# A change to a kernel

A Trainium2 kernel in Tile. Each change is traced through the code before it is run; then its result is given, and at the end why.

## The inputs

From the reference program:

~~~python
D_MODEL = 2048
BATCH = 1
SEQ = 512
DEPTH = 2
HEAD_DIM = 128
RET_HEADS = 6
RET_W = RET_HEADS * HEAD_DIM
RET_CHUNK = 128
DIFF_HEADS = 4
DIFF_QK = HEAD_DIM // 2
DIFF_W = DIFF_HEADS * HEAD_DIM
Q_BLOCK = 128
LRU_W = 768
LRU_BLOCKS = 8
LRU_BW = LRU_W // LRU_BLOCKS
CONV_W = 4
LRU_C = 8.0
D_MIX = RET_W + DIFF_W + LRU_W
SPLIT_SIZES = (RET_W, RET_W, RET_W, RET_W,
               DIFF_W, DIFF_W, DIFF_W, DIFF_W,
               LRU_W, LRU_W)
D_IN = sum(SPLIT_SIZES)
ROPE_THETA = 10000.0
EPS = 1e-6
kernel_name = "hybrid_retention_diffattn_rglru_block"
_drawn_inputs = setup_inputs
def setup_inputs(seed: int = 0) -> dict:
    key = jax.random.key(seed)
    ks = jax.random.split(key, 20)
    f32 = jnp.float32
    x = jax.random.normal(ks[0], (BATCH, SEQ, D_MODEL), f32)
    positions = jnp.broadcast_to(jnp.arange(SEQ, dtype=jnp.int32), (BATCH, SEQ))
    pre_norm_g = 1.0 + 0.05 * jax.random.normal(ks[1], (DEPTH, D_MODEL), f32)
    w_in = jax.random.normal(ks[2], (DEPTH, D_MODEL, D_IN), f32) * (D_MODEL ** -0.5)
    diff_lambda_q1 = 0.1 * jax.random.normal(ks[3], (DEPTH, DIFF_QK), f32)
    diff_lambda_k1 = 0.1 * jax.random.normal(ks[4], (DEPTH, DIFF_QK), f32)
    diff_lambda_q2 = 0.1 * jax.random.normal(ks[5], (DEPTH, DIFF_QK), f32)
    diff_lambda_k2 = 0.1 * jax.random.normal(ks[6], (DEPTH, DIFF_QK), f32)
    diff_subln_g = 1.0 + 0.05 * jax.random.normal(ks[7], (DEPTH, HEAD_DIM), f32)
    lru_conv_w = jax.random.normal(ks[8], (DEPTH, CONV_W, LRU_W), f32) * (CONV_W ** -0.5)
    lru_conv_b = 0.01 * jax.random.normal(ks[9], (DEPTH, LRU_W), f32)
    lru_wa = jax.random.normal(ks[10], (DEPTH, LRU_BLOCKS, LRU_BW, LRU_BW), f32) * (LRU_BW ** -0.5)
    lru_ba = 0.01 * jax.random.normal(ks[11], (DEPTH, LRU_W), f32)
    lru_wx = jax.random.normal(ks[12], (DEPTH, LRU_BLOCKS, LRU_BW, LRU_BW), f32) * (LRU_BW ** -0.5)
    lru_bx = 0.01 * jax.random.normal(ks[13], (DEPTH, LRU_W), f32)
    u = jax.random.uniform(ks[14], (DEPTH, LRU_W), f32, minval=0.9, maxval=0.999)
    s = u ** (1.0 / LRU_C)
    lru_lambda = jnp.log(s) - jnp.log1p(-s)
    w_out = jax.random.normal(ks[15], (DEPTH, D_MIX, D_MODEL), f32) * (D_MIX ** -0.5)
    post_norm_g = 1.0 + 0.05 * jax.random.normal(ks[16], (DEPTH, D_MODEL), f32)
    return {"x": x, "positions": positions, "pre_norm_g": pre_norm_g, "w_in": w_in,
            "diff_lambda_q1": diff_lambda_q1, "diff_lambda_k1": diff_lambda_k1,
            "diff_lambda_q2": diff_lambda_q2, "diff_lambda_k2": diff_lambda_k2,
            "diff_subln_g": diff_subln_g, "lru_conv_w": lru_conv_w, "lru_conv_b": lru_conv_b,
            "lru_wa": lru_wa, "lru_ba": lru_ba, "lru_wx": lru_wx, "lru_bx": lru_bx,
            "lru_lambda": lru_lambda, "w_out": w_out, "post_norm_g": post_norm_g}
def setup_inputs(seed=0):
    import zlib
    import numpy as np
    out = dict(_drawn_inputs(seed))
    spreads = {}
    factors = {'lru_ba': 49.682, 'lru_bx': 29.224}
    for name, (base, spread) in spreads.items():
        noise = np.random.default_rng([zlib.crc32(name.encode()), seed]).standard_normal(out[name].shape)
        drawn = base * np.exp(spread * noise) if base else spread * noise
        out[name] = __import__('jax').numpy.asarray(drawn.astype(out[name].dtype))
    for name, factor in factors.items():
        out[name] = (out[name] * factor).astype(out[name].dtype)
    return out
~~~

## The kernel

This version passes the check below.

~~~python
import math
from collections import deque
from itertools import chain
from contextlib import ExitStack
from fractions import Fraction
import numpy as np
import concourse.bass as bass
import concourse.tile as tile
from concourse import mybir
from concourse._compat import with_exitstack
F32 = mybir.dt.float32
F32R = mybir.dt.float32r
I32 = mybir.dt.int32
BF16 = mybir.dt.bfloat16
AF = mybir.ActivationFunctionType
ALU = mybir.AluOpType
AX = mybir.AxisListType
PSUM = bass.MemoryType.PSUM
DRAM = bass.MemoryType.DRAM
P = 128
DM = 2048
S = 512
DEPTH = 2
NK = DM // P
NT = S // P
D_IN = 6656
D_MIX = 2048
RET_H = 6
DIFF_H = 4
LRU_W = 768
LRU_T = LRU_W // P
BW = 96
EPS = 1e-6
NU = 77
WBUFS = 3
NWARM = 12
C_RQ, C_RV, C_RG, C_DQ, C_DK, C_DV, C_DG, C_LX = 0, 1536, 2304, 3072, 3584, 4096, 4608, 5120
PP_G, PP_CW, PP_CB, PP_BA, PP_BX, PP_LAM, PP_SUB, PP_SB, PP_N = 0, 16, 40, 46, 52, 58, 64, 65, 69
CP_INV, CP_SGN, CP_KW, CP_KD, CP_G1, CP_G2, CP_N = 0, 1, 2, 8, 14, 20, 26
CM_ID, CM_RET, CM_DIFF, CM_N = 0, 128, 256, 768
_INV_RET = [
    1065353216, 1063071321, 1061099790, 1059396409, 1057924709, 1056341746, 1054144565, 1052246229,
    1050606087, 1049189025, 1047353397, 1045237791, 1043409929, 1041830679, 1040466226, 1038387316,
    1036350251, 1034590252, 1033069632, 1031712886, 1029442674, 1027481237, 1025786578, 1024322413,
    1022704600, 1020518671, 1018630055, 1016998312, 1015588504, 1013719326, 1011614550, 1009796049,
    1008224885, 1006867417, 1004756202, 1002729568, 1000978578, 999465745, 998072996, 995814407,
    993863012, 992177030, 990720361, 989067887, 986893149, 985014201, 983390812, 981988222,
    980085658, 977991660, 976182470, 974619350, 973268833, 971125476, 969109218, 967367195,
    965862107, 964433539, 962186513, 960245111, 958567761, 957118550, 955431585, 953267991,
]
_INV_DIFF = [
    1065353216, 1061157137, 1058010522, 1054337179, 1050798235, 1047712803, 1043732615, 1040747895,
    1036831949, 1033475085, 1030116802, 1026341397, 1023510243, 1019364175, 1016180025, 1012562930,
    1008981770, 1005959600, 1001931932, 998911607, 995049016, 991652109, 988353832, 984533390,
    981668463, 977573004, 974350870, 970790693, 967166816, 964208661, 960132947, 957076594,
]
def _pieces(scale, bits, count):
    rest = Fraction(62831853071795864769252867665590057683943387987502, 10 ** 49) * scale
    unit = Fraction(2) ** int(rest).bit_length()
    out = []
    for _ in range(count):
        unit /= 2 ** bits
        q = rest // unit * unit
        rest -= q
        out.append(float(q))
    return out
class Pass:
    def __init__(self, form, wsrc, kts, banks, act, evac, defer=False):
        self.form, self.wsrc, self.kts = form, wsrc, kts
        self.banks, self.act, self.evac, self.defer = banks, act, evac, defer
@with_exitstack
def tile_hybrid_trunk(ctx, tc, x, xt, pos, ppar, lamqk, w_in, gw, w_out, postg, cp, cm, out):
    nc = tc.nc
    V, A, G, T = nc.vector, nc.scalar, nc.gpsimd, nc.tensor
    ctx.enter_context(tc.manual_schedule(engines={mybir.EngineType.SP}))
    const = ctx.enter_context(tc.tile_pool(name="const", bufs=1))
    up = ctx.enter_context(tc.tile_pool(name="up", bufs=NU))
    wp = ctx.enter_context(tc.tile_pool(name="wp", bufs=WBUFS))
    tp = ctx.enter_context(tc.tile_pool(name="tp", bufs=8))
    pb = ctx.enter_context(tc.tile_pool(name="pb", bufs=4, space=PSUM))
    pm = ctx.enter_context(tc.tile_pool(name="pm", bufs=3, space=PSUM))
    pa = ctx.enter_context(tc.tile_pool(name="pa", bufs=1, space=PSUM))
    dp = ctx.enter_context(tc.tile_pool(name="dp", bufs=1, space=DRAM))
    uid = [0]
    def nm(s):
        uid[0] += 1
        return f"{s}_{uid[0]}"
    def U(s, dt=F32):
        return up.tile([P, S], dt, tag="u", name=nm(s))
    def tiny(s, n):
        t = tp.tile([P, 32], F32, tag="tiny", name=nm(s))
        return t[:, :n]
    def SM(s):
        return pm.tile([P, S], F32, tag="sm", name=nm(s))
    x2 = x.rearrange("b s d -> (b s) d")
    out2 = out.rearrange("b s d -> (b s) d")
    xs = dp.tile([S, DM], F32, name="xs")
    cmt = const.tile([P, CM_N], F32, name="cmt")
    cpt = const.tile([P, CP_N], F32, name="cpt")
    ident = cmt[:, CM_ID:CM_ID + P]
    mret = cmt[:, CM_RET:CM_RET + P]
    pp = []
    for l in range(DEPTH):
        pp.append(const.tile([P, PP_N], F32, name=f"pp{l}"))
    nc.scalar.dma_start(pp[0], ppar[0])
    nc.gpsimd.dma_start(cmt[:, :256], cm[:, :256])
    mhalf = const.tile([P, 8], F32, name="mhalf")
    G.memset(mhalf, -0.5)
    ones = const.tile([P, 1], F32, name="ones")
    G.memset(ones, 1.0)
    passes = []
    chunk_list = []
    chunk_tiles = {}
    loaded = [0]
    def load_chunk(i):
        p, c = chunk_list[i]
        raw = wp.tile([P, 2, S], F32, tag="raw", name=nm("raw"))
        hi = wp.tile([P, 2, S], F32R, tag="whi", name=nm("whi"))
        lo = wp.tile([P, 2, S], F32R, tag="wlo", name=nm("wlo"))
        src = p.wsrc[c].rearrange("p (k c) -> p k c", k=2)
        for a, b in (((0, 1), (1, 2)) if i == 0 else ((0, 2),)):
            if i == 0:
                load_xt(a)
            nc.sync.dma_start(raw[:, a:b, :], src[:, a:b, :])
            A.copy(hi[:, a:b, :], raw[:, a:b, :])
            V.tensor_tensor(lo[:, a:b, :], raw[:, a:b, :], hi[:, a:b, :], op=ALU.subtract)
        chunk_tiles[i] = (hi, lo)
    def ensure(i):
        while loaded[0] <= min(i, len(chunk_list) - 1):
            load_chunk(loaded[0])
            loaded[0] += 1
    side = deque()
    def pump(n=1):
        for _ in range(n):
            for g in list(side)[:2]:
                try:
                    next(g)
                except StopIteration:
                    side.remove(g)
    def drain():
        while side:
            pump()
    cbase = [0]
    def run_pass(p):
        nb = len(p.banks)
        ps = {b: pb.tile([P, S], F32, tag="big", name=nm("big")) for b in p.banks}
        nch = len(p.kts) // 2
        base = cbase[0]
        cbase[0] += nch
        cnt = {b: 0 for b in p.banks}
        total = len(p.kts) * 3
        def mm(c, b):
            hi, lo = chunk_tiles[base + c]
            for kk in range(2):
                ah, al = p.act[p.kts[2 * c + kk]]
                for wt, at in ((hi, ah), (hi, al), (lo, ah)):
                    if p.form == "A":
                        lhsT, rhs = wt[:, kk, b * P:(b + 1) * P], at
                    else:
                        lhsT, rhs = at[:, b * P:(b + 1) * P], wt[:, kk, :]
                    T.matmul(ps[b], lhsT=lhsT, rhs=rhs, start=(cnt[b] == 0), stop=(cnt[b] == total - 1))
                    cnt[b] += 1
            if cnt[b] == total:
                p.evac(b, ps[b])
        order = []
        rest = 0
        if p.defer:
            order += [(c, b) for c in range(2) for b in p.banks[:2]]
            order += [(c, b) for b in p.banks[2:] for c in range(2)]
            rest = 2
        tail = nch - (2 if nb == 4 else 3)
        for c in range(rest, tail):
            order += [(c, b) for b in p.banks]
        for b in p.banks:
            order += [(c, b) for c in range(tail, nch)]
        for n, (c, b) in enumerate(order):
            ensure(base + max(c, n // nb) + 2)
            mm(c, b)
            if n % 2 == 1:
                pump()
        for c in range(nch):
            del chunk_tiles[base + c]
    cos_r = const.tile([P, S], F32, name="cos_r")
    sin_r = const.tile([P, S], F32, name="sin_r")
    cos_d = const.tile([P, S], F32, name="cos_d")
    sin_d = const.tile([P, S], F32, name="sin_d")
    magic = 12582912.0
    def tables():
        pi_ = U("posi", I32)
        nc.gpsimd.dma_start(pi_, pos.rearrange("b s -> (b s)").partition_broadcast(P))
        nc.gpsimd.dma_start(cpt, cp)
        nc.gpsimd.dma_start(cmt[:, 256:], cm[:, 256:])
        nc.gpsimd.dma_start(pp[1], ppar[1])
        r = U("ang")
        V.tensor_copy(r, pi_)
        V.tensor_scalar(r, r, cpt[:, CP_INV:CP_INV + 1], None, op0=ALU.mult)
        yield
        tau = 2.0 * math.pi
        def turns(src, unit):
            k = U("turn")
            V.tensor_scalar(k, src, 1.0 / unit, magic, op0=ALU.mult, op1=ALU.add)
            V.tensor_scalar(k, k, -magic, None, op0=ALU.add)
            return k
        def take(k, piece):
            V.scalar_tensor_tensor(r, k, -piece, r, op0=ALU.mult, op1=ALU.add)
        pA = _pieces(32768, 10, 6)
        pB = _pieces(1, 8, 6)
        pC = _pieces(1, 16, 3)
        k1 = turns(r, tau * 32768)
        take(k1, pA[0])
        take(k1, pA[1])
        yield
        k2 = turns(r, tau)
        take(k2, pB[0])
        take(k2, pB[1])
        take(k1, pA[2])
        yield
        k3 = turns(r, tau)
        take(k3, pC[0])
        take(k2, pB[2])
        take(k1, pA[3])
        yield
        k4 = turns(r, tau)
        take(k4, pC[0])
        take(k4, pC[1])
        take(k3, pC[1])
        yield
        for k, q in ((k2, pB[3]), (k1, pA[4]), (k2, pB[4]), (k1, pA[5]), (k2, pB[5]), (k3, pC[2]), (k4, pC[2])):
            take(k, q)
        lim = 3.1415925
        V.tensor_scalar(r, r, lim, -lim, op0=ALU.min, op1=ALU.max)
        yield
        rc = U("rc")
        V.scalar_tensor_tensor(rc, r, -1.0, r, op0=ALU.mult, op1=ALU.max)
        V.tensor_scalar(rc, rc, -1.0, math.pi / 2, op0=ALU.mult, op1=ALU.add)
        yield
        A.activation(sin_r[0:64, :], r[0:64, :], AF.Sin)
        A.activation(sin_r[64:128, :], r[0:64, :], AF.Sin, scale=-1.0)
        A.activation(cos_r[0:64, :], rc[0:64, :], AF.Sin)
        A.activation(cos_r[64:128, :], rc[0:64, :], AF.Sin)
        yield
        sg = cpt[64:128, CP_SGN:CP_SGN + 1]
        A.activation(sin_d[0:64, :], r[64:128, :], AF.Sin, scale=sg)
        A.activation(sin_d[64:128, :], r[64:128, :], AF.Sin, scale=sg)
        A.activation(cos_d[0:64, :], rc[64:128, :], AF.Sin)
        A.activation(cos_d[64:128, :], rc[64:128, :], AF.Sin)
        yield
    ssx = const.tile([P, NT, 4], F32, name="ssx")
    ssy = const.tile([P, NT, 4], F32, name="ssy")
    rstd = const.tile([P, NT], F32, name="rstd")
    junk = const.tile([P, S], F32, name="junk")
    lamneg = const.tile([P, DEPTH], F32, name="lamneg")
    lruc = const.tile([P, DEPTH, LRU_T], F32, name="lruc")
    subg = const.tile([P, DEPTH], F32, name="subg")
    def rsqrt_mean(dst, src, n, w):
        t = tiny("ms", w)
        V.tensor_scalar(t, src, 1.0 / n, EPS, op0=ALU.mult, op1=ALU.add)
        G.tensor_tensor(dst, t, mhalf[:, :w], op=ALU.pow)
    def layer_params(l):
        lam_init = 0.8 - 0.6 * math.exp(-0.3 * l)
        lq = U("lq")
        nc.gpsimd.dma_start(lq[:, :256], lamqk[l].partition_broadcast(P))
        d = tiny("dots", 2)
        for j in range(2):
            V.tensor_tensor(lq[:, 256 + 64 * j:320 + 64 * j], lq[:, 128 * j:128 * j + 64],
                            lq[:, 128 * j + 64:128 * j + 128], op=ALU.mult)
            V.tensor_reduce(d[:, j:j + 1], lq[:, 256 + 64 * j:320 + 64 * j], op=ALU.add, axis=AX.X)
        yield
        two = tiny("two", 8)
        V.memset(two, 2.0)
        log2e = 1.4426950408889634
        V.tensor_scalar(d, d, log2e, None, op0=ALU.mult)
        e = tiny("e", 2)
        G.tensor_tensor(e, two[:, :2], d, op=ALU.pow)
        yield
        V.tensor_tensor(lamneg[:, l:l + 1], e[:, 1:2], e[:, 0:1], op=ALU.subtract)
        V.tensor_scalar(lamneg[:, l:l + 1], lamneg[:, l:l + 1], -lam_init, None, op0=ALU.add)
        V.tensor_scalar(subg[:, l:l + 1], pp[l][:, PP_SUB:PP_SUB + 1], 1.0 - lam_init, None, op0=ALU.mult)
        lam = pp[l][:, PP_LAM:PP_LAM + LRU_T]
        na = tiny("na", LRU_T)
        V.tensor_scalar(na, lam, -1.0, None, op0=ALU.mult)
        V.tensor_tensor(na, na, lam, op=ALU.min)
        V.tensor_scalar(na, na, log2e, None, op0=ALU.mult)
        u = tiny("u", LRU_T)
        G.tensor_tensor(u, two[:, :LRU_T], na, op=ALU.pow)
        yield
        den = tiny("den", LRU_T)
        V.tensor_scalar(den, u, 2.0, None, op0=ALU.add)
        V.reciprocal(den, den)
        V.tensor_tensor(u, u, den, op=ALU.mult)
        s2 = tiny("s2", LRU_T)
        V.tensor_tensor(s2, u, u, op=ALU.mult)
        acc = tiny("acc", LRU_T)
        V.tensor_scalar(acc, s2, 1.0 / 19, 1.0 / 17, op0=ALU.mult, op1=ALU.add)
        for n in (15, 13, 11, 9, 7, 5, 3, 1):
            V.tensor_tensor(acc, acc, s2, op=ALU.mult)
            V.tensor_scalar(acc, acc, 1.0 / n, None, op0=ALU.add)
        V.tensor_tensor(acc, acc, u, op=ALU.mult)
        mn = tiny("mn", LRU_T)
        V.tensor_scalar(mn, lam, 0.0, None, op0=ALU.min)
        V.scalar_tensor_tensor(acc, acc, -2.0, mn, op0=ALU.mult, op1=ALU.add)
        V.tensor_scalar(lruc[:, l, :], acc, 8.0, None, op0=ALU.mult)
        yield
    def layer_rstd(st):
        ss = tiny("ss", NT)
        V.tensor_reduce(ss, ssx, op=ALU.add, axis=AX.X)
        rsqrt_mean(rstd, ss, DM, NT)
        yield
        ps = SM("rsb")
        for tb in range(NT):
            rb = tp.tile([P, P], F32, tag="rb", name=nm("rb"), bufs=2)
            V.tensor_copy(rb, rstd[:, tb:tb + 1].to_broadcast([P, P]))
            T.transpose(ps[:, tb * P:(tb + 1) * P], rb, ident)
        st["rsb"] = U("rsb")
        V.tensor_copy(st["rsb"], ps)
        yield
    def rope(st, raw, dst, key, kind):
        t2 = U("rt2")
        if kind == "ret":
            V.tensor_tensor(t2[64:128, :], raw[0:64, :], sin_r[0:64, :], op=ALU.mult)
            V.tensor_tensor(t2[0:64, :], raw[64:128, :], sin_r[64:128, :], op=ALU.mult)
            G.tensor_tensor(raw, raw, cos_r, op=ALU.mult)
        else:
            for a, b in ((0, 32), (32, 0), (64, 96), (96, 64)):
                V.tensor_tensor(t2[b:b + 32, :], raw[a:a + 32, :], sin_d[a:a + 32, :], op=ALU.mult)
            G.tensor_tensor(raw, raw, cos_d, op=ALU.mult)
        G.tensor_tensor(raw, raw, t2, op=ALU.add)
        dst[key] = raw
        yield
    def evac_rope(st, ps, dst, key, kind):
        raw = U("qk")
        V.tensor_tensor(raw, ps, st["rsb"], op=ALU.mult)
        side.append(rope(st, raw, dst, key, kind))
    def diff_attention(l, st):
        dq, dk, dv = st["dq"], st["dk"], st["dv"]
        st["dod"] = {}
        units = [(i, h) for i in range(NT) for h in range(DIFF_H)]
        s0s, s1s, wts, accs, pws = {}, {}, {}, {}, {}
        def stage_a(i, h):
            n = (i + 1) * P
            if h == 0:
                s0s[i] = tiny("s0", 4)
                s1s[i] = tiny("s1", 4)
            mx = tiny("mx", 2)
            prob = []
            sc = []
            for c in range(2):
                ps = SM("sc")
                sc.append(ps)
                T.matmul(ps[:, :n], lhsT=dq[h][c * 64:(c + 1) * 64, i * P:(i + 1) * P],
                         rhs=dk[h][c * 64:(c + 1) * 64, :n], start=True, stop=True)
            for c in range(2):
                V.tensor_tensor_reduce(out=sc[c][:, :n], in0=sc[c][:, :n],
                                       in1=cmt[:, CM_DIFF + S - n:CM_DIFF + S], scale=1.0, scalar=-3e38,
                                       op0=ALU.add, op1=ALU.max, accum_out=mx[:, c:c + 1])
            V.tensor_scalar(mx, mx, -0.125, None, op0=ALU.mult)
            for c, sums in ((0, s0s[i]), (1, s1s[i])):
                p = U("pr")
                A.activation(p[:, :n], sc[c][:, :n], AF.Exp, bias=mx[:, c:c + 1], scale=0.125,
                             accum_out=sums[:, h:h + 1])
                prob.append(p)
            cc = tiny("cc", 1)
            V.reciprocal(cc, s1s[i][:, h:h + 1])
            V.scalar_tensor_tensor(cc, cc, lamneg[:, l:l + 1], s0s[i][:, h:h + 1], op0=ALU.mult, op1=ALU.mult)
            V.scalar_tensor_tensor(prob[0][:, :n], prob[1][:, :n], cc, prob[0][:, :n], op0=ALU.mult, op1=ALU.add)
            pws[i, h] = prob[0]
        def stage_b(i, h):
            n = (i + 1) * P
            w = pws.pop((i, h))
            ps = SM("wT")
            for kb in range(i + 1):
                T.transpose(ps[:, kb * P:(kb + 1) * P], w[:, kb * P:(kb + 1) * P], ident)
            wt = U("wT")
            A.copy(wt[:, :n], ps[:, :n])
            wts[i, h] = wt
        def stage_c(i, h):
            if h == 0:
                accs[i] = pa.tile([P, S], F32, tag="acc", name=nm("acc"))
            wt = wts.pop((i, h))
            for kb in range(i + 1):
                T.matmul(accs[i][:, h * P:(h + 1) * P], lhsT=wt[:, kb * P:(kb + 1) * P],
                         rhs=dv[kb][:, h * P:(h + 1) * P], start=(kb == 0), stop=(kb == i))
            if h == DIFF_H - 1:
                o = U("dod")
                V.tensor_copy(o, accs[i])
                sq = U("dsq")
                A.activation(sq, accs[i], AF.Square)
                ss = tiny("dss", 4)
                V.tensor_reduce(ss, sq.rearrange("p (h e) -> p h e", h=DIFF_H), op=ALU.add, axis=AX.X)
                r0 = tiny("r0", 4)
                V.reciprocal(r0, s0s[i])
                V.tensor_tensor(ss, ss, r0, op=ALU.mult)
                V.tensor_tensor(ss, ss, r0, op=ALU.mult)
                f = tiny("df", 4)
                rsqrt_mean(f, ss, P, 4)
                V.tensor_tensor(f, f, r0, op=ALU.mult)
                o3 = o.rearrange("p (h e) -> p h e", h=DIFF_H)
                V.tensor_tensor(o3, o3, f[:, :, None].to_broadcast([P, DIFF_H, P]), op=ALU.mult)
                st["dod"][i] = o
        for n in range(len(units) + 2):
            if n < len(units):
                stage_a(*units[n])
            if 0 <= n - 1 < len(units):
                stage_b(*units[n - 1])
            if 0 <= n - 2 < len(units):
                stage_c(*units[n - 2])
            yield
            if units[min(n, 15)][0] >= 2:
                yield
    def evac_dv(st):
        def f(tb, ps):
            t = U("dv")
            A.activation(t, ps, AF.Identity, scale=rstd[:, tb:tb + 1])
            st["dv"][tb] = t
        return f
    def silu_gate(ps, tb, width, name):
        s = U(name)
        A.activation(s[:, :width], ps, AF.Sigmoid, scale=rstd[:, tb:tb + 1])
        return s
    def evac_dg(st):
        def f(tb, ps):
            s = silu_gate(ps, tb, S, "dgs")
            V.scalar_tensor_tensor(s, ps, rstd[:, tb:tb + 1], s, op0=ALU.mult, op1=ALU.mult)
            st["dg"][tb] = s
        return f
    def diff_final(l, st):
        for tb in range(NT):
            V.tensor_tensor(st["dod"][tb], st["dod"][tb], st["dg"][tb], op=ALU.mult)
        yield
        for h in range(DIFF_H):
            ps = SM("dT")
            for tb in range(NT):
                T.transpose(ps[:, tb * P:(tb + 1) * P], st["dod"][tb][:, h * P:(h + 1) * P], ident)
            hi, lo = U("mhi", F32R), U("mlo", F32R)
            A.activation(hi, ps, AF.Identity, scale=subg[:, l:l + 1])
            V.scalar_tensor_tensor(lo, ps, subg[:, l:l + 1], hi, op0=ALU.mult, op1=ALU.subtract)
            st["mix"][6 + h] = (hi, lo)
            yield
    def lru_half(l, st, hf):
        pr = pp[l]
        wts = []
        for g in range(2):
            raw, hi, lo = U("gwr"), U("gwh", F32R), U("gwl", F32R)
            nw = 4 * BW
            nc.gpsimd.dma_start(raw[:BW, :nw], gw[l, hf, g])
            A.copy(hi[:BW, :nw], raw[:BW, :nw])
            V.tensor_tensor(lo[:BW, :nw], raw[:BW, :nw], hi[:BW, :nw], op=ALU.subtract)
            wts.append((hi, lo))
        yield
        xc, xh, xl = [], [], []
        x4h, x4l = U("x4h", F32R), U("x4l", F32R)
        for j in range(3):
            t = 3 * hf + j
            lx = st["lx"][t]
            cw = [pr[:, PP_CW + 4 * t + q:PP_CW + 4 * t + q + 1] for q in range(4)]
            c = U("xc")
            V.tensor_scalar(c, lx, cw[3], pr[:, PP_CB + t:PP_CB + t + 1], op0=ALU.mult, op1=ALU.add)
            for q in (2, 1, 0):
                d = 3 - q
                V.scalar_tensor_tensor(c[:, d:], lx[:, :S - d], cw[q], c[:, d:], op0=ALU.mult, op1=ALU.add)
            h = U("xh", F32R)
            A.copy(h, c)
            A.copy(x4h[32 * j:32 * j + 32, :], c[BW:P, :])
            lo = U("xl", F32R)
            V.tensor_tensor(lo[:BW, :], c[:BW, :], h[:BW, :], op=ALU.subtract)
            V.tensor_tensor(x4l[32 * j:32 * j + 32, :], c[BW:P, :], h[BW:P, :], op=ALU.subtract)
            xc.append(c), xh.append(h), xl.append(lo)
            yield
        xh.append(x4h), xl.append(x4l)
        gates = [[U("gt") for _ in range(3)] for _ in range(2)]
        for g in range(2):
            wh, wl = wts[g]
            for b in range(4):
                ps = SM("gate")
                cols = slice(b * BW, (b + 1) * BW)
                for n, (wt, at) in enumerate(((wh, xh[b]), (wh, xl[b]), (wl, xh[b]))):
                    T.matmul(ps[:BW, :], lhsT=wt[:BW, cols], rhs=at[:BW, :], start=(n == 0), stop=(n == 2))
                if b < 3:
                    bcol = (PP_BA, PP_BX)[g] + 3 * hf + b
                    A.activation(gates[g][b][:BW, :], ps[:BW, :], AF.Sigmoid, bias=pr[:BW, bcol:bcol + 1])
                else:
                    bcol = PP_SB + 2 * g + hf
                    for j in range(3):
                        A.activation(gates[g][j][BW:P, :], ps[32 * j:32 * j + 32, :], AF.Sigmoid,
                                     bias=pr[32 * j:32 * j + 32, bcol:bcol + 1])
                yield
        for j in range(3):
            G.tensor_tensor(gates[1][j], gates[1][j], xc[j], op=ALU.mult)
        nms, as_ = [], []
        for j in range(3):
            t = 3 * hf + j
            c = lruc[:, l, t:t + 1]
            a = U("la")
            A.activation(a, gates[0][j], AF.Exp, scale=c)
            th = U("lt")
            A.activation(th, gates[0][j], AF.Tanh, scale=c)
            a2 = gates[0][j]
            G.tensor_tensor(a2, a, a, op=ALU.mult)
            V.scalar_tensor_tensor(a2, a2, 1.0, th, op0=ALU.add, op1=ALU.mult)
            nms.append(a2), as_.append(a)
            yield
        for j in range(3):
            t = 3 * hf + j
            A.activation(nms[j], nms[j], AF.Sqrt, scale=-1.0)
            V.tensor_tensor(nms[j], nms[j], gates[1][j], op=ALU.mult)
            h = U("lh")
            V.tensor_tensor_scan(h, as_[j], nms[j], 0.0, op0=ALU.mult, op1=ALU.add)
            st["lh"][t] = h
            yield
    def evac_lx(st, ps, t):
        o = U("lx")
        V.tensor_tensor(o, ps, st["rsb"], op=ALU.mult)
        st["lx"][t] = o
    def evac_lg(st, ps, t):
        o = U("lg")
        V.tensor_tensor(o, ps, st["rsb"], op=ALU.mult)
        s = U("lgs")
        A.activation(s, o, AF.Sigmoid)
        G.tensor_tensor(s, s, o, op=ALU.mult)
        st["lg"][t] = s
    def lru_final(st):
        for t in range(LRU_T):
            m = st["lh"][t]
            V.tensor_tensor(m, m, st["lg"][t], op=ALU.mult)
            hi, lo = U("mhi", F32R), U("mlo", F32R)
            A.copy(hi, m)
            V.tensor_tensor(lo, m, hi, op=ALU.subtract)
            st["mix"][10 + t] = (hi, lo)
            yield
    def ret_head(l, st, h):
        q, k, v = st["rq"][h], st["rk"][h], st["rv"][h]
        ps = SM("rs")
        for n in range(NT):
            T.matmul(ps[:, n * P:(n + 1) * P], lhsT=k[:, n * P:(n + 1) * P], rhs=q[:, n * P:(n + 1) * P],
                     start=True, stop=True)
        pk = SM("rk")
        for n in range(NT - 1):
            T.transpose(pk[:, n * P:(n + 1) * P], k[:, n * P:(n + 1) * P], ident)
        sT = U("sT")
        V.scalar_tensor_tensor(sT.rearrange("p (n i) -> p n i", n=NT), ps.rearrange("p (n i) -> p n i", n=NT),
                               cpt[:, CP_KW + h:CP_KW + h + 1], mret[:, None, :].to_broadcast([P, NT, P]),
                               op0=ALU.mult, op1=ALU.mult)
        kn = U("kn")
        A.activation(kn[:, :384], pk[:, :384], AF.Identity, scale=cpt[:, CP_KD + h:CP_KD + h + 1])
        yield
        pv = SM("kv")
        for n in range(NT - 1):
            T.matmul(pv[:, n * P:(n + 1) * P], lhsT=kn[:, n * P:(n + 1) * P], rhs=v[:, n * P:(n + 1) * P],
                     start=True, stop=True)
        dec = math.exp(P * math.log1p(-(2.0 ** (-5 - h))))
        sst = U("rst")
        V.tensor_copy(sst[:, :P], pv[:, :P])
        for n in (1, 2):
            V.scalar_tensor_tensor(sst[:, n * P:(n + 1) * P], sst[:, (n - 1) * P:n * P], dec,
                                   pv[:, n * P:(n + 1) * P], op0=ALU.mult, op1=ALU.add)
        yield
        po = SM("ro")
        for n in range(NT):
            T.matmul(po[:, n * P:(n + 1) * P], lhsT=sT[:, n * P:(n + 1) * P], rhs=v[:, n * P:(n + 1) * P],
                     start=True, stop=(n == 0))
            if n:
                T.matmul(po[:, n * P:(n + 1) * P], lhsT=q[:, n * P:(n + 1) * P],
                         rhs=sst[:, (n - 1) * P:n * P], start=False, stop=True)
        sq = U("rsq")
        A.activation(sq, po, AF.Square)
        ss = tiny("rss", 4)
        V.tensor_reduce(ss, sq.rearrange("p (n e) -> p n e", n=NT), op=ALU.add, axis=AX.X)
        V.tensor_scalar(ss, ss, cpt[:, CP_G2 + h:CP_G2 + h + 1], EPS, op0=ALU.mult, op1=ALU.add)
        f = tiny("rf", 4)
        G.tensor_tensor(f, ss, mhalf[:, :4], op=ALU.pow)
        V.tensor_scalar(f, f, cpt[:, CP_G1 + h:CP_G1 + h + 1], None, op0=ALU.mult)
        o = U("ro")
        V.tensor_tensor(o.rearrange("p (n e) -> p n e", n=NT), po.rearrange("p (n e) -> p n e", n=NT),
                        f[:, :, None].to_broadcast([P, NT, P]), op=ALU.mult)
        st["ro"][h] = o
        del st["rq"][h], st["rk"][h], st["rv"][h]
        yield
    def ret_all(l, st, heads):
        for h in heads:
            yield from ret_head(l, st, h)
    def ret_final(st, heads):
        for h in heads:
            o = st["ro"].pop(h)
            G.tensor_tensor(o, o, st["rg"][h], op=ALU.mult)
            ps = SM("rT")
            for tb in range(NT):
                T.transpose(ps[:, tb * P:(tb + 1) * P], o[:, tb * P:(tb + 1) * P], ident)
            hi, lo = U("mhi", F32R), U("mlo", F32R)
            A.copy(hi, ps)
            V.tensor_tensor(lo, ps, hi, op=ALU.subtract)
            st["mix"][h] = (hi, lo)
            yield
    def evac_rvg(st, items):
        def f(tb, ps):
            gl = [j for j, (kind, h) in enumerate(items) if kind == "g"]
            if gl:
                g0, g1 = gl[0] * P, (gl[-1] + 1) * P
                s = silu_gate(ps[:, g0:g1], tb, g1 - g0, "rgs")
            for j, (kind, h) in enumerate(items):
                d = st["rv" if kind == "v" else "rg"]
                if h not in d:
                    d[h] = U("r" + kind)
                dst = d[h][:, tb * P:(tb + 1) * P]
                src = ps[:, j * P:(j + 1) * P]
                if kind == "v":
                    if j % 2:
                        A.activation(dst, src, AF.Identity, scale=rstd[:, tb:tb + 1])
                    else:
                        V.tensor_scalar(dst, src, rstd[:, tb:tb + 1], None, op0=ALU.mult)
                else:
                    V.scalar_tensor_tensor(dst, src, rstd[:, tb:tb + 1], s[:, j * P - g0:(j + 1) * P - g0],
                                           op0=ALU.mult, op1=ALU.mult)
        return f
    def load_x(l, st):
        src = x2 if l == 0 else xs
        for tb in range(NT):
            for n in range(4):
                t = U("xr")
                nc.sync.dma_start(t, src[tb * P:(tb + 1) * P, n * S:(n + 1) * S])
                st["xr"][tb, n] = t
                if n % 2:
                    yield
    def evac_y(l, st, n):
        def f(tb, ps):
            y = U("y")
            A.activation(junk, ps, AF.Square, accum_out=ssy[:, tb, n:n + 1])
            st["y"][tb, n] = y
            if n == 3:
                ss = tiny("sy", 1)
                V.tensor_reduce(ss, ssy[:, tb, :], op=ALU.add, axis=AX.X)
                st["ry"][tb] = tiny("ry", 1)
                rsqrt_mean(st["ry"][tb], ss, DM, 1)
            V.tensor_tensor(y, ps, st["pg"][n], op=ALU.mult)
            if n == 3 and l == DEPTH - 1:
                for q in range(4):
                    finish(l, st, tb, q)
            elif n == 3:
                if tb % 2:
                    for q in range(4):
                        for t in (tb - 1, tb):
                            finish(l, st, t, q)
                    if l < DEPTH - 1:
                        for q in range(4):
                            for t in (tb - 1, tb):
                                A.activation(junk, st["y"][t, q], AF.Square, accum_out=ssx[:, t, q:q + 1])
        return f
    def finish(l, st, tb, n):
        last = l == DEPTH - 1
        rs, y, xr = st["ry"][tb], st["y"][tb, n], st["xr"].pop((tb, n))
        if last and n == 3:
            A.activation(y, y, AF.Identity, scale=rs)
            G.tensor_tensor(y, y, xr, op=ALU.add)
        else:
            V.scalar_tensor_tensor(y, y, rs, xr, op0=ALU.mult, op1=ALU.add)
        dst = out2 if last else xs
        eng = nc.sync if last and tb >= 2 else nc.gpsimd
        eng.dma_start(dst[tb * P:(tb + 1) * P, n * S:(n + 1) * S], y)
        if not last:
            hn = st["next"]["h"]
            ps = SM("hT")
            for j in range(4):
                T.transpose(ps[:, j * P:(j + 1) * P], y[:, j * P:(j + 1) * P], ident)
            for j in range(4):
                k = 4 * n + j
                if k not in hn:
                    hn[k] = (U("hhi", F32R), U("hlo", F32R))
                hi, lo = (t[:, tb * P:(tb + 1) * P] for t in hn[k])
                g = pp[l + 1][:, PP_G + k:PP_G + k + 1]
                A.activation(hi, ps[:, j * P:(j + 1) * P], AF.Identity, scale=g)
                V.scalar_tensor_tensor(lo, ps[:, j * P:(j + 1) * P], g, hi, op0=ALU.mult, op1=ALU.subtract)
    def new_state():
        return {k: {} for k in ("h", "dq", "dk", "dv", "dg", "lx", "lg", "lh", "rq", "rk", "rv", "rg", "ro",
                                "mix", "y", "ry", "xr", "pg")}
    states = [new_state() for _ in range(DEPTH)]
    for l in range(DEPTH - 1):
        states[l]["next"] = states[l + 1]
    allk = list(range(NK))
    outk = list(range(10, 16)) + list(range(0, 10))
    layer_passes = []
    for l in range(DEPTH):
        st = states[l]
        W = w_in[l]
        tbs = list(range(NT))
        def A_(c0, evac):
            return Pass("A", W[c0 // S], allk, tbs, st["h"], evac)
        def B_(c0, evac, defer=False):
            return Pass("B", W[c0 // S], allk, tbs, st["h"], evac, defer)
        def ev_rq(st, base):
            def f(b, ps):
                i = base + b
                evac_rope(st, ps, st["rq"] if i < 6 else st["rk"], i % 6, "ret")
            return f
        def ev_l(st, base):
            def f(b, ps):
                i = base + b
                if i < 6:
                    evac_lx(st, ps, i)
                else:
                    evac_lg(st, ps, i - 6)
            return f
        seq = [
            (B_(C_DV, evac_dv(st), l > 0), []),
            (A_(C_DQ, lambda b, ps, st=st: evac_rope(st, ps, st["dq"], b, "diff")), []),
            (A_(C_DK, lambda b, ps, st=st: evac_rope(st, ps, st["dk"], b, "diff")),
             [lambda st=st, l=l: diff_attention(l, st)]),
            (A_(C_LX, ev_l(st, 0)), [lambda st=st, l=l: lru_half(l, st, 0)]),
            (A_(C_LX + 512, ev_l(st, 4)), [lambda st=st, l=l: lru_half(l, st, 1)]),
            (A_(C_LX + 1024, ev_l(st, 8)), [lambda st=st: lru_final(st)]),
            (A_(C_RQ, ev_rq(st, 0)), []),
            (A_(C_RQ + 512, ev_rq(st, 4)), []),
            (A_(C_RQ + 1024, ev_rq(st, 8)), []),
            (B_(C_RV, evac_rvg(st, [("v", 0), ("v", 1), ("v", 2), ("v", 3)])),
             [lambda st=st, l=l: ret_all(l, st, range(4))]),
            (B_(C_RV + 512, evac_rvg(st, [("v", 4), ("v", 5), ("g", 0), ("g", 1)])),
             [lambda st=st, l=l: ret_all(l, st, (4, 5))]),
            (B_(C_RV + 1024, evac_rvg(st, [("g", 2), ("g", 3), ("g", 4), ("g", 5)])),
             [lambda st=st: ret_final(st, range(6))]),
            (B_(C_DG, evac_dg(st)), [lambda st=st, l=l: diff_final(l, st)]),
        ]
        WO = w_out[l]
        for n in range(4):
            groups = [tbs] if n < 3 else [[0, 1], [2, 3]]
            for g in groups:
                seq.append((Pass("B", WO[n], outk, g, st["mix"], evac_y(l, st, n)), []))
        layer_passes.append(seq)
        for p, _ in seq:
            passes.append(p)
            for c in range(len(p.kts) // 2):
                chunk_list.append((p, c))
    st = states[0]
    xts = {}
    def load_xt(k):
        xts[k] = U("xT")
        nc.sync.dma_start(xts[k], xt[k * P:(k + 1) * P, :])
    def start_h(k):
        hi, lo = U("hhi", F32R), U("hlo", F32R)
        g = pp[0][:, PP_G + k:PP_G + k + 1]
        A.activation(hi, xts[k], AF.Identity, scale=g)
        V.scalar_tensor_tensor(lo, xts[k], g, hi, op0=ALU.mult, op1=ALU.subtract)
        st["h"][k] = (hi, lo)
    def start_norm():
        acc = U("xsq")
        for k in range(NK):
            sq = acc if k == 0 else U("xs2")
            A.activation(sq, xts[k], AF.Square)
            if k:
                V.tensor_tensor(acc, acc, sq, op=ALU.add)
            if k % 2:
                yield
        yield
        ps = SM("ssx")
        for tb in range(NT):
            T.matmul(ps[:, tb:tb + 1], lhsT=acc[:, tb * P:(tb + 1) * P], rhs=ones, start=True, stop=True)
        V.tensor_copy(ssx[:, :, 0], ps[:, :NT])
        V.memset(ssx[:, :, 1:], 0.0)
        yield from layer_rstd(st)
    warm = const.tile([P, S], BF16, name="warm")
    G.memset(warm, 0.0)
    wps = SM("warm")
    for n in range(NWARM):
        T.matmul(wps, lhsT=warm[:, :P], rhs=warm, start=(n == 0), stop=(n == NWARM - 1))
    V.tensor_copy(junk[:, :1], wps[:, :1])
    for k in range(NK):
        if k % 2 == 0 and k < 6:
            ensure(k // 2)
        if k > 1:
            load_xt(k)
        start_h(k)
    for l in range(DEPTH):
        st = states[l]
        if l == 0:
            side.append(chain(start_norm(), tables(), layer_params(0), layer_params(1)))
        else:
            side.append(layer_rstd(st))
        for i, (p, tasks) in enumerate(layer_passes[l]):
            if i == 13:
                drain()
            if i in (13, 14, 15, 16):
                n = i - 13
                st["pg"][n] = U("pg")
                nc.gpsimd.dma_start(st["pg"][n], postg[l, n * S:(n + 1) * S].partition_broadcast(P))
            if i == 15:
                side.append(load_x(l, st))
            run_pass(p)
            for t in tasks:
                side.append(t())
def _constants():
    f32 = np.float32
    idx = np.arange(P, dtype=np.float64)
    lg = np.log1p(-np.power(2.0, -5.0 - np.arange(RET_H)))
    cp = np.zeros((P, CP_N), f32)
    cp[:64, CP_INV] = np.array(_INV_RET, np.uint32).view(f32)
    cp[64:96, CP_INV] = np.array(_INV_DIFF, np.uint32).view(f32)
    cp[96:128, CP_INV] = np.array(_INV_DIFF, np.uint32).view(f32)
    cp[:, CP_SGN] = np.where(np.arange(P) >= 96, -1.0, 1.0)
    sc = P ** -0.5
    cp[:, CP_KW:CP_KW + 6] = np.exp(-(idx[:, None] + 1.0) * lg[None, :]) * sc
    cp[:, CP_KD:CP_KD + 6] = np.exp((P - 1.0 - idx[:, None]) * lg[None, :]) * sc
    cp[:, CP_G1:CP_G1 + 6] = np.exp((idx[:, None] + 1.0) * lg[None, :])
    cp[:, CP_G2:CP_G2 + 6] = np.exp(2.0 * (idx[:, None] + 1.0) * lg[None, :]) / P
    cm = np.zeros((P, CM_N), f32)
    cm[:, CM_ID:CM_ID + P] = np.eye(P)
    i = np.arange(P)
    cm[:, CM_RET:CM_RET + P] = (i[None, :] >= i[:, None])
    cm[:, CM_DIFF + 384:CM_DIFF + 512] = np.where(i[None, :] <= i[:, None], 0.0, -1e30)
    return cp, cm
def _lru_order():
    order = []
    for hf in range(2):
        for j in range(3):
            order += range((4 * hf + j) * BW, (4 * hf + j + 1) * BW)
            order += range((4 * hf + 3) * BW + 32 * j, (4 * hf + 3) * BW + 32 * j + 32)
    return np.array(order)
def _param_block(inp, lru):
    f32 = np.float32
    pp = np.zeros((DEPTH, P, PP_N), f32)
    pp[:, :, PP_G:PP_G + NK] = np.asarray(inp["pre_norm_g"]).reshape(DEPTH, NK, P).transpose(0, 2, 1)
    cw = np.asarray(inp["lru_conv_w"])[:, :, lru].reshape(DEPTH, 4, LRU_T, P)
    pp[:, :, PP_CW:PP_CW + 24] = cw.transpose(0, 3, 2, 1).reshape(DEPTH, P, 24)
    for col, name in ((PP_CB, "lru_conv_b"), (PP_BA, "lru_ba"), (PP_BX, "lru_bx"), (PP_LAM, "lru_lambda")):
        v = np.asarray(inp[name])[:, lru]
        pp[:, :, col:col + LRU_T] = v.reshape(DEPTH, LRU_T, P).transpose(0, 2, 1)
    pp[:, :, PP_SUB] = np.asarray(inp["diff_subln_g"])
    for g, name in enumerate(("lru_ba", "lru_bx")):
        for hf in range(2):
            pp[:, :BW, PP_SB + 2 * g + hf] = np.asarray(inp[name])[:, (4 * hf + 3) * BW:(4 * hf + 4) * BW]
    return pp
def _gate_blocks(inp):
    w = np.stack([np.asarray(inp["lru_wa"]), np.asarray(inp["lru_wx"])], axis=1)
    w = w.reshape(DEPTH, 2, 2, 4, BW, BW)
    return w.transpose(0, 2, 1, 4, 3, 5).reshape(DEPTH, 2, 2, BW, 4 * BW)
def _chunks(w):
    d, r, c = w.shape
    w = w.reshape(d, r // (2 * P), 2, P, c // S, S)
    return w.transpose(0, 4, 1, 3, 2, 5).reshape(d, c // S, r // (2 * P), P, 2 * S)
def kernel(**inputs):
    import concourse.bacc as _bacc
    from concourse.bass_utils import run_bass_kernel_spmd as _run
    cp, cm = _constants()
    lru = _lru_order()
    x = np.asarray(inputs["x"])
    w_in, w_out = np.asarray(inputs["w_in"]), np.asarray(inputs["w_out"])
    cols = np.concatenate([np.arange(C_LX), C_LX + lru, C_LX + LRU_W + lru])
    rows = np.concatenate([D_MIX - LRU_W + lru, np.arange(D_MIX - LRU_W)])
    lam = np.concatenate([np.asarray(inputs[f"diff_lambda_{n}"]) for n in ("q1", "k1", "q2", "k2")], axis=1)
    arrays = {
        "in_x": x,
        "in_xt": x[0].T,
        "in_pos": np.asarray(inputs["positions"]),
        "in_ppar": _param_block(inputs, lru),
        "in_lamqk": lam,
        "in_w_in": _chunks(w_in[:, :, cols]),
        "in_gw": _gate_blocks(inputs),
        "in_w_out": _chunks(w_out[:, rows, :]),
        "in_postg": np.asarray(inputs["post_norm_g"]),
        "in_cp": cp,
        "in_cm": cm,
    }
    arrays = {k: np.ascontiguousarray(v) for k, v in arrays.items()}
    nc = _bacc.Bacc("TRN2", target_bir_lowering=False, num_devices=1)
    args = [nc.dram_tensor(k, v.shape, mybir.dt.from_np(v.dtype), kind="ExternalInput").ap()
            for k, v in arrays.items()]
    args.append(nc.dram_tensor("out_0", (1, S, DM), F32, kind="ExternalOutput").ap())
    with tile.TileContext(nc) as tc:
        tile_hybrid_trunk(tc, *args)
    r = _run(nc, [arrays], core_ids=[0])
    return r.results[0]["out_0"]
~~~

## The check

Each version is built for the chip and then run in the instruction-level simulator with its race detector on. The run must end, and the outputs must be finite and agree with the reference within bounds. A version can fail by a data race, a semaphore race, a deadlock, NaN or inf, wrong values, a read of memory that it has not written, or a refusal by the build. The simulator fills memory that was never written with NaN and refuses most reads of bytes that still belong to an earlier tile. Tile gives a tile its slot at its first write; tiles of one tag take their slots in the order in which the code first writes them, while other ready work may be reordered; a deadlock over slots is found when the kernel is built. The race detector takes semaphore waits and drains, with what follows from them, as order. Queue order serves between TensorE's matmuls and transposes, except in the row-tile case below; on another engine it does not order a compute instruction's write after an earlier compute instruction's read, whatever the distance. It also counts as data races, when nothing orders them, two engines on one PSUM bank and 32-partition quadrant, reads included; two matmuls from different row tiles of one tiling mode into one bank and quadrant; and two Pool instructions in which different Q7 cores both read or both write the same 16 partitions, the cores being counted from each operand's start partition. A wait on an engine's compute instruction covers its earlier compute instructions. Most reads of SBUF or PSUM bytes last written under another tensor's name are refused, padding included.

## Change 1, to the kernel above

~~~diff
--- before.py
+++ after.py
@@ -33,7 +33,8 @@
 EPS = 1e-6
 NU = 77
 WBUFS = 3
-NWARM = 12
+NWARM = 8
+XLEAD = {0: 0, 1: 1, 2: 2, 4: 3, 5: 4, 6: 5}
 C_RQ, C_RV, C_RG, C_DQ, C_DK, C_DV, C_DG, C_LX = 0, 1536, 2304, 3072, 3584, 4096, 4608, 5120
 PP_G, PP_CW, PP_CB, PP_BA, PP_BX, PP_LAM, PP_SUB, PP_SB, PP_N = 0, 16, 40, 46, 52, 58, 64, 65, 69
 CP_INV, CP_SGN, CP_KW, CP_KD, CP_G1, CP_G2, CP_N = 0, 1, 2, 8, 14, 20, 26
@@ -103,11 +104,11 @@
     for l in range(DEPTH):
         pp.append(const.tile([P, PP_N], F32, name=f"pp{l}"))
     nc.scalar.dma_start(pp[0], ppar[0])
-    nc.gpsimd.dma_start(cmt[:, :256], cm[:, :256])
     mhalf = const.tile([P, 8], F32, name="mhalf")
     G.memset(mhalf, -0.5)
     ones = const.tile([P, 1], F32, name="ones")
     G.memset(ones, 1.0)
+    A.activation(ones, ones, AF.Identity)
     passes = []
     chunk_list = []
     chunk_tiles = {}
@@ -189,7 +190,7 @@
         pi_ = U("posi", I32)
         nc.gpsimd.dma_start(pi_, pos.rearrange("b s -> (b s)").partition_broadcast(P))
         nc.gpsimd.dma_start(cpt, cp)
-        nc.gpsimd.dma_start(cmt[:, 256:], cm[:, 256:])
+        nc.gpsimd.dma_start(cmt, cm)
         nc.gpsimd.dma_start(pp[1], ppar[1])
         r = U("ang")
         V.tensor_copy(r, pi_)
@@ -761,8 +762,8 @@
         T.matmul(wps, lhsT=warm[:, :P], rhs=warm, start=(n == 0), stop=(n == NWARM - 1))
     V.tensor_copy(junk[:, :1], wps[:, :1])
     for k in range(NK):
-        if k % 2 == 0 and k < 6:
-            ensure(k // 2)
+        if k % 2 == 0 and k // 2 in XLEAD:
+            ensure(XLEAD[k // 2])
         if k > 1:
             load_xt(k)
         start_h(k)
~~~

### Trace

1. Hunks in order.
- H1: `NWARM` 12 → 8 (matmuls into `wps`, tag "sm"); new table `XLEAD`.
- H2: removes `nc.gpsimd.dma_start(cmt[:, :256], cm[:, :256])`, the early load of `ident` and `mret`; adds `A.activation(ones, ones, AF.Identity)`.
- H3: `tables()` loads all of `cmt`, columns 0..767, instead of 256..767.
- H4: the startup loop calls `ensure(XLEAD[k // 2])`; touches tags "raw", "whi", "wlo" (`WBUFS = 3`) and the SP queue.

2. H1. `start=(n == 0), stop=(n == NWARM - 1)` still bracket trips 0..7, so the group stays whole.

3. H2, added activation. `G.memset(ones, 1.0)` writes the [128,1] fp32 SBUF tile first; ScalarE rewrites 1.0 in place. Its neighbours on ScalarE are the `pp[0]` DMA and the first `A.copy` into `hi`, which touch other tiles. The reader `rhs=ones` gets a tracked dependency on the activation.

4. H2 and H3: who writes `cmt[:, 0:128]` before the first read of `ident`? The only writer is now the DMA in `tables()`. The side queue gets `chain(start_norm(), tables(), layer_params(0), layer_params(1))`, so `tables()` is traced only after `start_norm()` is exhausted. `start_norm` ends with `yield from layer_rstd(st)`, which holds `T.transpose(ps[:, tb * P:(tb + 1) * P], rb, ident)`.
Pump count in pass 0 (8 chunks × 4 banks = 32 entries, 16 pumps, one generator in `side`):
- pumps 1..8: the yields at odd k;
- pump 9: the bare `yield`;
- pump 10: the `ssx` matmuls and `rstd`;
- pump 11: four transposes reading `ident`, tb = 0..3;
- pump 12: `tables()` starts and traces `nc.gpsimd.dma_start(cmt, cm)`.
The transposes come before the first write of `cmt` in program order. Tile sees a read followed by a write, so the DMA waits for the transposes rather than the reverse. At run time these transposes read 512 bytes per partition that nobody wrote. If the value passed, NaN would go into `st["rsb"]`. The suspicion holds.

5. H4 by hand. `k // 2` takes 0..7; keys 3 and 7 are absent.
- k=0: `ensure(0)` loads xt0, xt1, chunk 0; k=2: chunk 1; k=4: chunk 2, as before.
- k=6: none.
- k=8: `ensure(3)` loads chunk 3; k=10: chunk 4; k=12: chunk 5.
- k=14: none.
SP order: xt0, raw0a, xt1, raw0b, raw1, xt2, xt3, raw2, xt4..xt7, raw3, xt8, xt9, raw4, xt10, xt11, raw5, xt12..xt15. `tc.manual_schedule(engines={mybir.EngineType.SP})` is taken to keep it.

6. Is there a slot cycle? Each tag has three slots, first written in code order.
- raw3 needs raw0 released: its `A.copy` and subtract need only free slots hi0, lo0. raw4 and raw5 likewise follow raw1 and raw2, with hi1, hi2 free. SP never waits on chunks 3..5 here.
- hi3 needs hi0 released, after the four `mm(0, b)`, which read `p.act[0]`, `p.act[1]`, written by `start_h(0)`, `start_h(1)` before hi3.
- hi4 needs `mm(1, b)`: h2, h3 and the order on TensorE, where chunk 0 precedes. hi5 needs `mm(2, b)`: h4, h5.
- The "big" tiles: four banks, `bufs=4`, all free in pass 0. `defer` is False for l=0, so the order runs c = 0, 1, 2, …
Every matmul that frees a slot needs only earlier-traced work. Chunk 6 is traced inside `run_pass` at n=16 (`max(4, 4) + 2`), after every `load_xt`; raw6 waits for raw3's release, which follows hi3. The slot waits form a chain and no cycle.

7. H4 bookkeeping. `chunk_tiles` holds 0..5 when pass 0 begins; `ensure` skips loaded indices through `loaded[0]`, and `del chunk_tiles[base + c]` removes 0..7 after the pass. The tag "u" count is unchanged, since `load_chunk` allocates only from `wp`, apart from `load_xt` at i=0.

8. Other `cmt` readers. `cmt[:, CM_DIFF + S - n:CM_DIFF + S]` in `diff_attention` is traced after pass 2, and `mret` in `ret_head` later still; both follow pump 12 and are ordered after the full load. Shape [128, 768] matches `cm`.

9. Weighing. The slot chain of step 6 closes, so a build deadlock is unlikely. One doubt remains: a tile gets its slot at its first write, and here `cmt` is read before any write, so the builder might object or find a cycle; the Trainium skill does not say. The printed lines show a certain fault on every schedule: the transposes in `layer_rstd` read `ident` before `cmt` is loaded. The forecast is a read of unwritten memory, with NaN in `rsb` as the follow-on.

Verdict before the run: it reads memory that it has not written, or goes out of bounds (chance of passing: 3 in 100).

### Result

The version read memory that it had not written, or went out of bounds.

~~~text
RuntimeError: Attempt to read data for sbuf tensor cmt_81 (id: 6) accessed memory that's uninitialized
~~~

## Trying a fix

Step 4 found this fault: the message's `cmt_81` is the `cmt` tile whose `ident` columns `layer_rstd` reads. A repair must trace the load ahead of `layer_rstd`; starting `start_norm` with it keeps both the single full load and its absence from kernel setup.

~~~diff
--- before.py
+++ after.py
@@ -191,5 +191,4 @@
         nc.gpsimd.dma_start(pi_, pos.rearrange("b s -> (b s)").partition_broadcast(P))
         nc.gpsimd.dma_start(cpt, cp)
-        nc.gpsimd.dma_start(cmt, cm)
         nc.gpsimd.dma_start(pp[1], ppar[1])
         r = U("ang")
@@ -741,4 +740,5 @@
         st["h"][k] = (hi, lo)
     def start_norm():
+        nc.gpsimd.dma_start(cmt, cm)
         acc = U("xsq")
         for k in range(NK):
~~~

The load is now traced at pump 1 and the transposes at pump 11, so they wait for written columns; every other `cmt` reader comes later. The DMA adds no tile. Chunks 3 to 5 are still traced before the matmuls that free their `WBUFS = 3` slots. Those matmuls need only earlier activations, so a deadlock looks unlikely, provided ScalarE and VectorE work is reordered past the blocked copies. Chance of passing: 84 in 100.

The patched version passed the check.

The run confirms that the forward load cures the fault and that the preloaded chunks close without a deadlock; it was not run on a chip, and no hunk was tested alone. "Those matmuls need only earlier activations" is too narrow: they also read `lo` and `al` tiles, which VectorE writes. The proviso about reordering is not needed: the ScalarE and VectorE work that those matmuls need is traced before the blocked copies, as step 6 found. The patch gives up part of the load's delay, and the transposes now wait for all 768 columns. Any point traced before the transposes would also do, such as the end of `start_norm()`, before `yield from layer_rstd(st)`; none of these was run.

## Why change 1 failed

The rule comes from the message: here, the bytes of `cmt` must be written before they are read. The order comes from the code.

In the passing kernel these transposes were protected by `nc.gpsimd.dma_start(cmt[:, :256], cm[:, :256])`, traced in the setup before `side` existed.

A chip would be harmed too (not run): the Trainium skill, "TensorE: Matmul & The Clock Gate", describes a transpose as a matmul with the identity as one operand, so unloaded bytes would likely corrupt `st["rsb"]`.

The trace in hindsight. Step 4 decided it, and its count of 32 entries and 16 pumps holds on a recount.

The result settles the doubt of step 9: the build accepted a read before the first write, and the simulator refused the read, so NaN in `rsb` was never reached. The patched version keeps `XLEAD`, the shorter `NWARM` and the added activation, which supports steps 2, 3, 6 and 7 for the check only. Step 5's reading of `tc.manual_schedule` was an assumption about the builder. No second fault showed.

To carry over. When a load of a constant tile is merged into or moved to a generator that is traced later, find the first reader of each slice of that tile and step through the yields to confirm that the load is traced before it.
